# A change to a kernel

A Trainium2 kernel in raw Bass. Each change is traced through the code before it is run; then its result is given, and at the end why.

## The inputs

From the reference program:

~~~python
D_MODEL = 1024
BATCH = 1
SEQ = 256
DEPTH = 2
GRID_W = 64
CTX_LEN = 256
N_EVEN = (DEPTH + 1) // 2
N_ODD = DEPTH // 2
DN_ALPHA = (2 * DEPTH) ** 0.25
DN_BETA = (8 * DEPTH) ** -0.25
LN_EPS = 1e-6
D_FF = 2816
HY_W = D_MODEL // 2
HY_ORDER = 2
HY_IN = (HY_ORDER + 1) * HY_W
HY_EMB = 33
HY_FO = 64
HY_TARGET = 1e-2
HY_FAST = 0.3
HY_SLOW = 1.5
RW_W = D_MODEL - HY_W
RW_N = 64
RW_H = RW_W // RW_N
RW_DECAY_LORA = 64
RW_A_LORA = 64
RW_GATE_LORA = 128
RW_GN_EPS = 64e-5
RW_IN = 3 * RW_W + 2 * RW_DECAY_LORA + 2 * RW_A_LORA + RW_GATE_LORA
EV_IN = HY_IN + RW_IN
GLA_H = 4
GLA_DK = D_MODEL // 2
GLA_DV = D_MODEL
GLA_HK = GLA_DK // GLA_H
GLA_HV = GLA_DV // GLA_H
GLA_GATE_LORA = 16
GLA_NORMALIZER = 16.0
GLA_CHUNK = 64
GLA_EPS = 1e-5
OD_IN = 2 * GLA_DK + 2 * GLA_DV + 2 * GLA_GATE_LORA
kernel_name = "hyena_rwkv7_gla_prefix_trunk"
~~~

The reference program's inputs, by name, type and shape:

~~~text
x: float32 [1, 256, 1024]
c: float32 [1, 1024]
ctx: float32 [1, 256, 1024]
c_ctx: float32 [1024]
ada_w: float32 [2, 1024, 9216]
ada_b: float32 [2, 9216]
ln_g: float32 [2, 3, 1024]
ln_b: float32 [2, 3, 1024]
ffn_wg: float32 [2, 2, 1024, 2816]
ffn_wu: float32 [2, 2, 1024, 2816]
ffn_wd: float32 [2, 2, 2816, 1024]
ev_w_in: float32 [1, 1024, 3456]
ev_w_out: float32 [1, 1024, 1024]
hy_conv_w: float32 [1, 3, 1536]
hy_conv_b: float32 [1, 1536]
hy_f_w1: float32 [1, 33, 64]
hy_f_b1: float32 [1, 64]
hy_f_freq1: float32 [1, 64]
hy_f_w2: float32 [1, 64, 64]
hy_f_b2: float32 [1, 64]
hy_f_freq2: float32 [1, 64]
hy_f_w3: float32 [1, 64, 2048]
hy_skip: float32 [1, 2, 512]
rw_mu: float32 [1, 1920]
rw_w0: float32 [1, 2, 512]
rw_w_up: float32 [1, 2, 64, 512]
rw_a0: float32 [1, 2, 512]
rw_a_up: float32 [1, 2, 64, 512]
rw_g_up: float32 [1, 128, 512]
rw_k_k: float32 [1, 512]
rw_k_a: float32 [1, 512]
rw_r_k: float32 [1, 8, 64]
rw_gn_g: float32 [1, 512]
rw_gn_b: float32 [1, 512]
od_w_in: float32 [1, 1024, 3104]
od_w_out: float32 [1, 1024, 1024]
gla_g_up: float32 [1, 2, 16, 512]
gla_g_b: float32 [1, 2, 512]
gla_norm_g: float32 [1, 256]
~~~

## The kernel

This version passes the check below. Parts that the changes do not touch are left out, as marked.

~~~python
import math
from contextlib import ExitStack
import numpy as np
import concourse.bass as bass
from concourse import mybir
F32 = mybir.dt.float32
F32R = mybir.dt.float32r
U8 = mybir.dt.uint8
ALU = mybir.AluOpType
ACT = mybir.ActivationFunctionType
P = 128
D = 1024
# ... lines 13 to 23 left out
CT = HW // P
# ... lines 25 to 29 left out
HK, HV = 128, 256
# ... lines 31 to 41 left out
LEVELS = 7
# ... lines 43 to 49 left out
    at = 0
# ... lines 51 to 53 left out
    at = P
# ... lines 55 to 57 left out
    at = 2 * P
# ... lines 59 to 63 left out
M_UP, M_LO, M_STRICT, M_GLA = 0, LEVELS, 2 * LEVELS, 2 * LEVELS + 4
LANE_LEVELS = 4
LANE = 1 << LANE_LEVELS
PE_LEVELS = LEVELS - LANE_LEVELS
SQUARE = P * P + P
# ... lines 69 to 72 left out
    for lv in range(LEVELS):
# ... lines 74 to 138 left out
def program(nc, A, K, out):
    chunks, piece0, arrival, holder = plan()
    with ExitStack() as ctx:
        def sb(name, n, dt=F32, parts=P):
            return ctx.enter_context(nc.sbuf_tensor(name, [parts, n], dt))
        h_kept = nc.dram_tensor("h_kept", (P, KT * NT), F32).ap()
        strict_kept = nc.dram_tensor("strict_kept", (16 * SQUARE,), F32).ap()
        inverse_kept = nc.dram_tensor("inverse_kept", (32 * SQUARE,), F32).ap()
# ... lines 147 to 162 left out
        arena = sb("arena", ARENA)
# ... lines 164 to 174 left out
        psum = ctx.enter_context(nc.psum_tensor("psum", [P, 8, 512], F32))
# ... lines 176 to 186 left out
        bank = [psum[:, b, :] for b in range(8)]
# ... lines 188 to 191 left out
        def S(name):
            if name not in sems:
                sems[name] = ctx.enter_context(nc.semaphore(name))
            return sems[name]
# ... lines 196 to 216 left out
            def step(self):
                self.n += 1
                return 1
# ... lines 220 to 260 left out
        state = arena[:, 42496:43008].rearrange("p (d c v) -> p d c v", d=2, c=CT)
        gate, kk = arena[:, 22528:24576], arena[:, 16384:18432]
        ar = arena[:, 0:4096].rearrange("p (b d c a t) -> p b d c a t", b=2, d=2, c=CT, a=2)
        bk0 = [at.rearrange("p (d c t) -> p d c t", d=2, c=CT) for at in (arena[:, 18432:19456], h[:, 2048:3072])]
        bk1 = arena[:, 19456:20480].rearrange("p (d c t) -> p d c t", d=2, c=CT)
# ... lines 266 to 271 stand in the diff
            return strict_home(gi).rearrange("p (d h t) -> p d h t", d=2, h=4)
        lane_n, lane_v, lane_p = h[:, 3072:3328], h[:, 3328:3584], h[:, 3584:4096]
# ... lines 274 to 281 stand in the diff
            flat = ap[:, row * LANE + col:row * LANE + col + 1]
# ... lines 283 to 290 stand in the diff
        decays = [[at.rearrange("p (c t) -> p c t", c=CT) for at in (arena[:, 38912:39424], arena[:, 39424:39936],
                                                                      rs[:, 0:512])],
                  [at.rearrange("p (c t) -> p c t", c=CT) for at in (tmp[:, 0:512], tmp[:, 512:1024],
# ... lines 294 to 296 left out
        carry = small[:, 32:64].rearrange("p (d c n) -> p d c n", d=2, c=CT)
        g_up_late = zk[:, 0:512]
        w_out_first = big[:, 4096:4096 + SLOT]
        def blocks(ap, m, which):
            lead = " ".join("abc"[:len(ap.shape) - 2])
            return ap.rearrange(f"p {lead} (g s m) -> p {lead} g s m", s=2, m=m)[(slice(None),) * (len(ap.shape)) + (which,)]
# ... lines 303 to 337 left out
        def piece_src(phase, g, q):
# ... lines 339 to 347 left out
            v_ = s_[:, 0:KT * cols].rearrange("p (k n) -> p k n", k=KT)
# ... lines 349 to 394 left out
        def _(sp):
            def free(n):
                if holder[n]:
                    sp.wait_ge(S("chunk_split"), holder[n])
            def load_ada(g, c):
                w = A["ada_w"][g // 3].rearrange("(k p) n -> p k n", p=P)
                if g and (g, c) != (1, 0):
                    sp.wait_ge(S("ada_used"), AN * g + c)
                at = 3 * D * (g % 3) + AC * c
                sp.dma_start(ada_buf(g, c), w[:, :, at:at + AC]).then_inc(S(f"ada_in{c}"), 16)
            def load_up(phase, g, c0, c):
                l, i = g // 3, (g % 3) // 2
                n = chunks[phase, g][c]
                dst = slot(n).rearrange("p (a k f) -> p a k f", a=2, k=KT)
# ... lines 409 to 426 left out
            def load_ffn(g, first_):
# ... lines 428 to 435 left out
                if g == 0:
                    sp.wait_ge(S("filt_dft"), 2)
                elif g == 2:
                    sp.wait_ge(S("mixed"), CT)
# ... lines 440 to 468 left out
                down_b(1)
                down_b(2)
# ... lines 471 to 480 stand in the diff
                sp.wait_ge(S("nm_zero"), 2)
                for i in range(2):
                    sp.dma_start(square_rows(inverse_kept, 16 * i, 16), h[:, 0:2048].rearrange("p (q t) -> p q t", t=P))\
                        .then_inc(S("h_moves"), 16)
                sp.wait_ge(S("h_moves"), 48)
# ... lines 486 to 511 stand in the diff
                sp.dma_start(dst, src).then_inc(S(name), 16)
            load_filter("ld_mlp", zT, K["k_zT"])
            load_filter("ld_mlp", fw1, A["hy_f_w1"][0])
            for i, name in enumerate(("hy_f_b1", "hy_f_freq1", "hy_f_b2", "hy_f_freq2")):
# ... lines 516 to 525 left out
            sp.wait_ge(S("ada_used"), 3)
# ... lines 527 to 529 left out
            sp.wait_ge(S("ada_used"), 4)
            for g in range(SUBS):
                if g == 1:
                    load_cols("even_in", g, A["ev_w_in"][0], EVEN)
                    inverse_blocks()
                    sp.wait_ge(S("slots_b"), 12)
                    sp.dma_start(g_up_late, A["rw_g_up"][0]).then_inc(S("ld_lora"), 16)
                    take_back(7)
                    sp.wait_ge(S("slots_a"), 14)
                    load_cols("even_out", g, A["ev_w_out"][0], [(0, 512)], home=w_out_first)
                    sp.wait_ge(S("z_mm"), 2 * PE_LEVELS * 8)
                    sp.wait_ge(S("r_mm"), 24)
                    sp.wait_ge(S("bk_turned"), 16)
                    sp.dma_start(h[:, :], h_kept).then_inc(S("h_moves"), 16)
                    sp.wait_ge(S("os_mm"), 16)
# ... lines 545 to 550 left out
            for n, (q, b) in enumerate(((0, 0), (0, 1), (1, 0))):
                sp.wait_ge(S("rows_out"), (1, 2, 4)[n])
# ... lines 553 to 555 left out
            sp.wait_ge(S("stored"), 16 * 16)
        @block.scalar
        def _(act):
            def load(name, dst, src):
                act.dma_start(dst, src).then_inc(S(name), 16)
# ... lines 561 to 584 left out
            for b in range(4):
                src = A["ctx"] if b < 2 else A["x"]
# ... lines 587 to 597 left out
            for k in range(KT):
                act.wait_ge(S("tok_turned"), k + 1)
                act.activation(hv[:, k], bank[1 + k % TOK_RING], ACT.Copy).then_inc(S("h_ready"), 1)
            def ada_out(g):
                act.wait_ge(S("ada_used"), AN * (g + 1))
                act.activation(ada_rows(g), ada_bank(g)[:, 0:AC], ACT.Copy).then_inc(S("ada_row"), 1)
            def hi(phase, g, q):
                n, pc, src = piece_at(phase, g, q)[0], piece0[phase, g] + q, piece_src(phase, g, q)
# ... lines 606 to 625 left out
            def u_round(g):
                T0 = 0 if g < 5 else SEG
                act.wait_ge(S("mods"), g + 1)
                for k in range(KT):
                    if g:
                        act.wait_ge(S("normed"), KT * (g - 1) + k + 1)
                    for dst in (uhs, us) if k == 0 else (us,):
                        for s_ in range(2) if g < 5 else (1,):
                            ins = act.activation(dst[:, k, s_], hs[:, k, s_], ACT.Identity,
                                                 scale=modv[:, 24 * (g % 3) + 8 + k, s_:s_ + 1],
# ... lines 636 to 646 left out
            def ffn_silu(g):
                f = FFN.index(g)
                TN = NT if g < 5 else SEG
# ... lines 650 to 693 left out
            def even_mixer():
# ... lines 695 to 697 left out
                def turned(n):
                    if n == 0:
                        act.wait_ge(S("chunk_split"), chunks["even_in", 1][5] + 1)
                    act.wait_ge(S("hy_turned"), n + 1)
                    act.activation((vtok, x1tok)[n % 2][:, n // 2], bank[Z_RING + n % 2], ACT.Copy).then_inc(S("vtok"), 1)
                for i in range(ZT):
                    if i > ZT - KT:
                        turned(i - ZT + KT - 1)
                    if i == ZT - 1:
                        act.wait_ge(S("z_done"), 20)
                        for c in range(CT):
                            act.activation(sgw[0][:, c * NT:(c + 1) * NT], zk[:, c * NT:(c + 1) * NT], ACT.Square,
                                           scale=col("k_k", c)).then_inc(S("kk_sq"), 1)
# ... lines 711 to 723 left out
                act.activation(kk_rs, kk_rs, ACT.Exp, scale=-0.5).then_inc(S("kk_norm"), 1)
                act.activation(bigt[:, 26], bigt[:, 26], ACT.Sigmoid).then_inc(S("lora_in"), 1)
                tile_of = lambda ap, c: ap[:, c * NT:(c + 1) * NT]
                for n in range(8):
# ... lines 728 to 730 left out
                    for d in range(2):
                        dst = tile_of(sgw[d] if n < 4 else a_first if d == 0 else aa[1], c)
# ... lines 733 to 736 left out
                for d in range(2):
                    for c in range(CT):
                        act.activation(tile_of(bonus if d else kd[0], c), tile_of(aa[1] if d else a_first, c), ACT.Identity,
                                       scale=col("k_a", c), bias=one_ka[:, c:c + 1]).then_inc(S("kd_f"), 1)
                def v_out(b):
                    act.wait_ge(S("v_turned"), b + 1)
                    act.activation(vt[:, b], bank[SPARE[b]], ACT.Copy).then_inc(S("vt"), 1)
# ... lines 744 to 771 left out
                act.wait_ge(S("sums"), 1)
                act.activation(small[:, 96:128], small[:, 64:96], ACT.Exp, scale=-DECAY).then_inc(S("edec"), 1)
# ... lines 774 to 779 left out
                act.activation(aa[0], a_first, ACT.Copy).then_inc(S("rates"), 1)
                def z_out(gi, lv):
                    m = 1 << lv
                    for d in range(2):
                        act.wait_ge(S("z_mm"), 2 * (PE_LEVELS * gi + lv - LANE_LEVELS) + d + 1)
                        act.activation(blocks(zs[:, d].rearrange("p h t -> p (h t)"), m, d),
                                       blocks(bank[d], m, d), ACT.Copy).then_inc(S("zs"), 1)
                def right_side_out(gi):
                    act.wait_ge(S("x_mm"), gi + 1)
                    for e in range(2):
                        dst = xs[:, :, 0].rearrange("p d (c e) v -> p e d c v", e=2)[:, e]
                        act.activation(dst, bank[6 + e][:, 0:256].rearrange("p (d c v) -> p d c v", d=2, c=2), ACT.Copy)\
                           .then_inc(S("xs"), 1)
                def keys_out(j, d):
# ... lines 794 to 799 stand in the diff
                    j, hf = gi // 2, gi % 2
                    z_out(gi, 4)
# ... lines 802 to 804 left out
                    if hf == 0 and j < 3:
# ... lines 806 to 810 left out
                            out_hi(1, yhy[:, k], k, NT)
                    z_out(gi, 6)
# ... lines 813 to 818 stand in the diff
                            act.activation(gate[:, c * NT:(c + 1) * NT], bank[2 + c % 2], ACT.Copy)\
                               .then_inc(S("lora_out"), 1)
                right_side_out(7)
                act.wait_ge(S("os_mm"), 16)
# ... lines 823 to 833 left out
                for i in range(4):
                    at = slice(i * NT, (i + 1) * NT)
                    act.wait_ge(S("mix_ln"), i + 1)
                    act.activation(gn_rstd[:, at], gn_rstd[:, at], ACT.Exp, scale=-0.5).then_inc(S("gn_rstd"), 1)
# ... lines 838 to 842 left out
            def odd_mixer():
# ... lines 844 to 847 left out
                for i, (q, kind, j) in enumerate(OD_TILES):
# ... lines 849 to 867 left out
                    for d, at in enumerate(LG_EXP):
                        if (kind, j) == at:
                            act.wait_ge(S("z1_done"), i + 1)
                            act.activation(lga[d], lga[d], ACT.Exp, scale=-1.0).then_inc(S("lg_exp"), 1)
# ... lines 872 to 875 left out
                    for d, at in enumerate(LG_FACTORS):
                        if (kind, j) == at:
# ... lines 878 to 883 left out
                            act.activation(fl(kh[d]), fl(kh[d]), ACT.Exp, scale=-sign / GLA_N).then_inc(S("lat_exp"), 1)
                for n, q in enumerate(TURNS):
                    act.wait_ge(S("ko_turned"), n + 1)
                    dst = kot[n // 2][:, n % 2] if n < 4 else kht[(n - 4) // 2][:, n % 2]
                    act.activation(dst, bank[q], ACT.Copy).then_inc(S("kot"), 1)
                for n in range(3):
                    act.wait_ge(S("gs_mm"), n + 2)
                    for c in range(4):
                        for d in range(2):
                            act.activation(gst[:, d, n + 1, c], bank[4 * (n % 2) + 2 * d + c // 2]
                                           [:, (c % 2) * HV:(c % 2 + 1) * HV], ACT.Identity,
                                           scale=gpair[:, d, c, n:n + 1]).then_inc(S("gkv"), 1)
# ... lines 896 to 902 left out
                for i in range(2):
                    act.wait_ge(S("go_sum"), i + 1)
                    act.activation(grs[:, 2 * i:2 * i + 2].rearrange("p c t -> p (c t)"), bank[i], ACT.Ln,
                                   scale=1.0 / HV, bias=eps[:, 1:2]).then_inc(S("mix_ln"), 1)
# ... lines 907 to 937 left out
        def _(pe):
            def mm(dst, w, x, first_, last):
                return pe.matmul(dst, w, x, start=first_, stop=last, skip_group_check=True)
# ... lines 941 to 1000 left out
            def response_of(o):
# ... lines 1002 to 1006 left out
                for a in range(2):
                    st, en = a == 0, a == 1
# ... lines 1009 to 1098 left out
            def norm(g):
                TN = NT if g < 4 else SEG
# ... lines 1101 to 1126 left out
            def even_mixer():
# ... lines 1128 to 1217 left out
                def by_parts(lv, dst, w, x, k, r, n):
                    m = 1 << lv
                    for at in range(0, P, max(64, 2 * m)):
                        if m < 32:
                            ks = rs_ = ns = slice(at, at + 64)
                        else:
                            ks, rs_, ns = (slice(at + m * i, at + m * i + m) for i in (k, r, n))
                        ins = mm(dst[rs_, ns], w[ks, rs_], x[ks, ns], True, True)
                    return ins
                def strict(gi):
                    j, hf = gi // 2, gi % 2
                    if gi == 0:
                        pe.wait_ge(S("first_slots"), 4)
                        pe.wait_ge(S("hy_done"), 2)
                    elif hf == 0:
                        pe.wait_ge(S("slots_a"), 4 * j)
                        pe.wait_ge(S("slots_b"), 4 * j - 2)
                    else:
                        pe.wait_ge(S("a_done"), 2 * gi)
                    for d in range(2):
                        for cc in range(2):
                            for e, hp in enumerate(half_rows):
                                ins = mm(bank[(0 if j == 0 else 2) + e][:, (2 * d + cc) * P:(2 * d + cc + 1) * P],
                                         bk0[j % 2][hp, d, 2 * hf + cc], ar[hp, j % 2, d, 2 * hf + cc, 0], True, True)
                    ins.then_inc(S("a_mm"), 1)
                def rest(gi, r):
                    j, hf = gi // 2, gi % 2
# ... lines 1245 to 1251 stand in the diff
                    elif hf == 0:
                        pe.wait_ge(S("slots_a"), 4 * j + 2)
                        if r:
                            pe.wait_ge(S("slots_b"), 4 * j)
                    for cc in range(2):
                        c = 2 * hf + cc
                        if r:
                            d = r - 1
                            for e, hp in enumerate(half_rows):
# ... lines 1261 to 1283 left out
                def right_side(gi):
                    j, hf = gi // 2, gi % 2
                    pe.wait_ge(S("r_done"), 6 * gi + 6)
                    if gi >= 2:
                        pe.wait_ge(S("state_new"), gi - 1)
                    for d in range(2):
                        for cc in range(2):
                            c = 2 * hf + cc
                            dst = [bank[6 + e][:, (2 * d + cc) * 64:(2 * d + cc + 1) * 64] for e in range(2)]
                            for e, hp in enumerate(half_rows):
                                mm(dst[e], ar[hp, j % 2, d, c, 0], state[hp, d, c], True, False)
                            for e in range(2):
                                hh = 2 * cc + e
                                ins = mm(dst[e], nm[:, d, hh, 1], vt[:, chunk_of(d, j), vcol(gi, hh)], False, True)
                    ins.then_inc(S("x_mm"), 1)
                def solve(gi):
                    tu = tus[gi % 2]
                    pe.wait_ge(S("xs"), 2 * gi + 2)
# ... lines 1302 to 1308 stand in the diff
                    if hf == 0 and j < 3:
                        pe.wait_ge(S("bkt"), 4 * j + 4)
                    for d in range(2):
                        pe.wait_ge(S("sa"), 2 * gi + d + 1)
                        for cc in range(2):
                            c = 2 * hf + cc
                            heads = [(2 * cc + e, hp, bank[6 + d][hp]) for e, hp in enumerate(half_rows)]
                            v = [vt[:, chunk_of(d, j), vcol(gi, hh)] for hh, _, _ in heads]
                            out_ = [b[:, cc * P:(cc + 1) * P] for _, _, b in heads]
                            new = [b[:, 2 * P + cc * 64:2 * P + (cc + 1) * 64] for _, _, b in heads]
                            for e, (hh, _, _) in enumerate(heads):
                                mm(out_[e], xs[:, d, 1, hh], nm[:, d, hh, 0], True, False)
                            for e, (hh, _, _) in enumerate(heads):
                                mm(out_[e], v[e], nm[:, d, hh, 2], False, False)
                            for e, (_, hp, _) in enumerate(heads):
                                ins = mm(out_[e], state[hp, d, c], ar[hp, j % 2, d, c, 1], False, True)
                            if j < 3:
                                for e, (hh, _, _) in enumerate(heads):
                                    mm(new[e], bkt[:, d, 0, vcol(gi, hh)], xs[:, d, 1, hh], True, False)
                                for e, (hh, _, _) in enumerate(heads):
                                    ins = mm(new[e], bkt[:, d, 1, vcol(gi, hh)], v[e], False, True)
                        ins.then_inc(S("os_mm"), 1)
# ... lines 1331 to 1337 stand in the diff
                            pe.wait_ge(S("bkt"), 4 * (gi // 2) + 4)
                    for d in range(2):
# ... lines 1340 to 1346 stand in the diff
                    if lv == LANE_LEVELS and gi % 2 and gi < 7:
                        pe.wait_ge(S("a_done"), 2 * (gi + 3))
                    for d in range(2):
# ... lines 1350 to 1359 stand in the diff
                strict(1)
                pe.wait_ge(S("prepared"), 1)
# ... lines 1362 to 1367 left out
                for gi in range(8):
                    j, hf = gi // 2, gi % 2
# ... lines 1370 to 1377 left out
                        outputs(gi - 1)
                    widen(gi, 5)
# ... lines 1380 to 1391 stand in the diff
                        pe.wait_ge(S("bkt"), 4 * j + 2)
# ... lines 1393 to 1400 stand in the diff
                        gates(2)
# ... lines 1402 to 1408 stand in the diff
                    pe.wait_ge(S("gn_sq"), i + 1)
                    mm(bank[4 + i], blk[:, :], gn_sq[:, i * NT:(i + 1) * NT], True, True).then_inc(S("gn_var"), 1)
                project_out(1, "even_out", NT, 4)
            def odd_mixer():
                first_pair(4, "odd_in", bank[0:2], slice(0, NT), ("z1_psum", "z1_psum"))
                for i, (q, kind, j) in enumerate(OD_TILES):
# ... lines 1415 to 1430 left out
                    for k in range(KT):
                        st, en = k == 0, k == KT - 1
# ... lines 1433 to 1522 left out
        def _(ve):
# ... lines 1524 to 1534 left out
                ve.tensor_scalar(turns, pre, 1 / TWO_PI, MAGIC, ALU.mult, ALU.add).then_inc(S("ve_steps"), v.step())
                ve.wait_ge(S("ve_steps"), v.n)
                ve.tensor_scalar(turns, turns, MAGIC, None, ALU.subtract).then_inc(S("ve_steps"), v.step())
# ... lines 1538 to 1546 left out
                ve.tensor_copy(par[:, i * P:i * P + n], bank[0][:, i * P:i * P + n]).then_inc(S("ve_steps"), v.step())
# ... lines 1548 to 1552 left out
            ve.tensor_scalar(cfv[:, 12:27, 0], mu, 0.5, None, ALU.mult).then_inc(S("ve_steps"), v.step())
            ve.tensor_scalar(cfv[:, 12:27, 2], mu, 0.5, None, ALU.mult).then_inc(S("ve_steps"), v.step())
            ve.tensor_scalar(cfv[:, 12:27, 1], mu, -1.0, 1.0, ALU.mult, ALU.add).then_inc(S("ve_steps"), v.step())
# ... lines 1556 to 1558 left out
                ve.tensor_scalar(scale_b, scale_b, 1.0, None, ALU.add).then_inc(S("ve_steps"), v.step())
# ... lines 1560 to 1571 left out
                ve.tensor_copy(sc2[:, :, 2 * AN - 1], sgc[:, 0:8]).then_inc(S("ve_steps"), v.step())
                ve.tensor_copy(sc2[:, :, 2 * AN - 2], sgc[:, 8:16]).then_inc(S("ve_steps"), v.step())
# ... lines 1574 to 1591 left out
                    ve.tensor_tensor(m[:, 0:8], m[:, 0:8], shift_b, ALU.add).then_inc(S("ve_steps"), v.step())
# ... lines 1593 to 1610 left out
                ve.tensor_tensor(tap_m[o], taps[o][:, 0], taps[o][:, 1], ALU.subtract).then_inc(S("ve_steps"), v.step())
# ... lines 1612 to 1623 left out
            def ffn_gate(g):
                f = FFN.index(g)
                TN = NT if g < 5 else SEG
# ... lines 1627 to 1654 left out
            def norm(g):
                T0, TN = (0, NT) if g < 4 else (SEG, SEG)
                first_, mean, mean_sq = (b[:, 0:TN] for b in stat_banks(g))
# ... lines 1658 to 1728 left out
            def even_mixer():
# ... lines 1730 to 1755 left out
                        ve.tensor_tensor(ft[0], re, kre, ALU.mult).then_inc(S("ve_steps"), v.step())
                        ve.tensor_tensor(ft[1], im, kim, ALU.mult).then_inc(S("ve_steps"), v.step())
                        ve.wait_ge(S("ve_steps"), v.n)
                        ve.tensor_tensor(yf[:, s, i], ft[0], ft[1], ALU.subtract).then_inc(S("ve_steps"), v.step())
                        ve.wait_ge(S("ve_steps"), v.n)
                        ve.tensor_tensor(ft[0], re, kim, ALU.mult).then_inc(S("ve_steps"), v.step())
                        ve.tensor_tensor(im, im, kre2, ALU.mult).then_inc(S("ve_steps"), v.step())
# ... lines 1763 to 1811 left out
                    ve.tensor_tensor(chunks, chunks, hb, ALU.subtract).then_inc(S("ve_steps"), v.step())
                ve.wait_ge(S("ve_steps"), v.n)
                ve.sem_inc(S("sums"), 1)
# ... lines 1815 to 1828 left out
                def take_strict(gi):
                    ve.wait_ge(S("a_mm"), gi + 1)
                    mk = mask_of[:, :, 0].unsqueeze(2).to_broadcast([P, 2, 2, P])
                    dst = strict_home(gi).rearrange("p (d c e t) -> p d c e t", d=2, c=2, e=2)
# ... lines 1833 to 1842 left out
                    ve.tensor_tensor(tile_of(zv, c), bank[SPARE[c]], tile_of(zv, c), ALU.mult).then_inc(S("ve_steps"), v.step())
# ... lines 1844 to 1855 left out
                def take_rest(gi, r):
                    ve.wait_ge(S("r_mm"), 3 * gi + r + 1)
                    for e in range(2):
                        src = bank[6 + e].rearrange("p (c a t) -> p c a t", c=2, a=2)
                        if r:
                            mk = mask_of[:, r - 1].unsqueeze(1).to_broadcast([P, 2, 2, P])
                            ve.copy_predicated(nm_of[:, r - 1, :, e, 1:3], mk, src).then_inc(S("r_done"), 1)
                        else:
                            mk = mask_of[:, :, 1].unsqueeze(2).to_broadcast([P, 2, 2, P])
                            ve.copy_predicated(nm_of[:, :, :, e, 0], mk, src).then_inc(S("r_done"), 1)
                def double(gi, lv):
                    m, tu = 1 << lv, tus[gi % 2]
                    for d in range(2):
                        um, tm = (M_UP, M_LO) if d == 0 else (M_LO, M_UP)
                        mask = lambda k, which: blocks(maskv[:, k + lv], m, which).unsqueeze(1)\
                            .to_broadcast([P, 4, 64 // m, m])
                        wide = lambda ap, which: blocks(ap.rearrange("p (h t) -> p h t", h=4), m, which)
# ... lines 1873 to 1884 stand in the diff
                        ve.wait_ge(S("sa_mm"), 2 * gi + d + 1)
                        ve.tensor_copy(xs[:, d, 1].rearrange("p h v -> p (h v)"), bank[6 + d][:, 0:256])\
# ... lines 1887 to 1910 stand in the diff
                        ve.tensor_reduce(out_, lane_p[:, 0:q * m ** 3].rearrange("p (q i j k) -> p q i j k", q=q, i=m, j=m),
                                         mybir.AxisListType.X, ALU.add).then_inc(S("ve_steps"), v.step())
                        ve.wait_ge(S("ve_steps"), v.n)
                    def products(m, left, right):
                        n = m ** 3
                        for q in range(LANE // (2 * m)):
                            at = 2 * m * q
# ... lines 1918 to 1923 stand in the diff
                        ve.tensor_tensor(p_, b_(lane_n, 0, 2, "qr"), b_(lane_v, 2, 3, "q-"), ALU.mult)                            .then_inc(S("ve_steps"), v.step())
                        ve.wait_ge(S("ve_steps"), v.n)
                        ve.tensor_tensor(b_(lane_n, 0, 3, "qr"), b_(lane_n, 0, 3, "qr"), p_, ALU.add)                            .then_inc(S("ve_steps"), v.step())
                        ve.wait_ge(S("ve_steps"), v.n)
                        ve.tensor_tensor(p_, b_(lane_n, 1, 2, "qc"), b_(lane_v, 0, 1, "q-"), ALU.mult)                            .then_inc(S("ve_steps"), v.step())
                        ve.wait_ge(S("ve_steps"), v.n)
# ... lines 1930 to 1961 stand in the diff
                    if gi:
                        take_rest(gi, 0)
# ... lines 1964 to 1966 left out
                            out_lo(1, yhy[:, k], k, NT)
                    if hf == 0 and j < 3:
# ... lines 1969 to 1982 stand in the diff
                    ve.scalar_tensor_tensor(out=o, in0=bank[c], scalar=-1 / 64.0, in1=o, op0=ALU.mult, op1=ALU.add)\
                        .then_inc(S("gn_centred"), 1)
                ve.wait_ge(S("gn_centred"), 4)
                for c in range(CT):
# ... lines 1987 to 1991 left out
                    ve.scalar_tensor_tensor(out=o, in0=o, scalar=col("gn_b", c), in1=tile_of(zv, c),
                                            op0=ALU.add, op1=ALU.add).then_inc(S("ve_steps"), v.step())
# ... lines 1994 to 1999 left out
            def odd_mixer():
# ... lines 2001 to 2011 left out
                    ve.tensor_tensor(lgb[d], lgb[d], lga[d], ALU.subtract).then_inc(S("ve_steps"), v.step())
# ... lines 2013 to 2021 left out
                        ve.tensor_tensor(kout[0], tot, gcs[0][:, :, 0:SEG], ALU.subtract).then_inc(S("ve_steps"), v.step())
# ... lines 2023 to 2038 left out
                    ve.tensor_tensor(kout[d], kout[d], gk[:, :, 0:SEG], ALU.mult).then_inc(S("ve_steps"), v.step())
                    ve.tensor_tensor(kh[d], gk[:, :, SEG:NT], kh[d], ALU.mult).then_inc(S("ve_steps"), v.step())
# ... lines 2041 to 2066 left out
                ve.tensor_tensor(pm[:, 0], pm[:, 0], pm[:, 1], ALU.add).then_inc(S("pm"), 1)
# ... lines 2068 to 2078 left out
                    ve.tensor_tensor(pair_(go), bank[4 + c], pair_(gog), ALU.mult).then_inc(S("ve_steps"), v.step())
# ... lines 2080 to 2104 left out
        def _(pool):
            def remainder(phase, g, q):
                pc, src = piece0[phase, g] + q, piece_src(phase, g, q)
# ... lines 2108 to 2217 left out
def kernel(**inputs):
# ... lines 2219 to 2222 left out
    for name, value in inputs.items():
        arr = np.ascontiguousarray(value)
        arrays["in_" + name] = arr
        A[name] = nc.dram_tensor("in_" + name, arr.shape, mybir.dt.from_np(arr.dtype), kind="ExternalInput").ap()
# ... lines 2227 to 2233 left out
~~~

## The check

Each version is built for the chip and then run in the instruction-level simulator with its race detector on. The run must end, and the outputs must be finite and agree with the reference within bounds. A version can fail by a data race, a semaphore race, a deadlock, NaN or inf, wrong values, a read of memory that it has not written, or a refusal by the build. The simulator fills memory that was never written with NaN and refuses most reads of bytes that still belong to an earlier tile.

## Change 1, to the kernel above

~~~diff
--- before.py
+++ after.py
@@ -266,6 +266,8 @@
         bkt = arena[:, 4096:6144].rearrange("p (d a c) -> p d a c", d=2, a=2)
         nm = arena[:, 6144:9216].rearrange("p (d h a t) -> p d h a t", d=2, h=4, a=3)
         nm_of = arena[:, 6144:9216].rearrange("p (d c e a t) -> p d c e a t", d=2, c=2, e=2, a=3)
+        def taken(groups):
+            return 2 * groups + 2 * min(groups, 6)
         def strict_home(gi):
             return arena[:, 9216:10240] if gi % 2 == 0 else h[:, gi // 2 % 2 * 1024:(gi // 2 % 2 + 1) * 1024]
         def strict_of(gi):
@@ -274,8 +276,8 @@
         def square_rows(kept, first_, n):
             return kept[first_ * SQUARE:(first_ + n) * SQUARE].rearrange("(q x) -> q x", q=n)[:, 0:P * P]\
                 .rearrange("q (p t) -> p q t", t=P)
-        def square_blocks(kept, first_):
-            v_ = kept[first_ * SQUARE:(first_ + 8) * SQUARE].rearrange("(l x) -> l x", l=64)
+        def square_blocks(kept, first_, n):
+            v_ = kept[first_ * SQUARE:(first_ + n) * SQUARE].rearrange("(l x) -> l x", l=8 * n)
             return v_[:, 0:LANE * P].rearrange("l (r t) -> l r t", t=P)[:, :, 0:LANE]
         def lane_block(ap, m, row, col, order):
             step = {"q": 2 * m * (LANE + 1), "r": LANE, "c": 1, "-": 0}
@@ -283,8 +285,9 @@
             count = {"q": LANE // (2 * m)}
             return bass.AP(tensor=flat.tensor, offset=flat.offset,
                            ap=[flat.ap[0]] + [[step[o], count.get(o, m)] for o in order])
-        tus = [at.rearrange("p (d a h t) -> p d a h t", d=2, a=2, h=4)
-               for at in (arena[:, 10240:12288], arena[:, 43008:45056])]
+        tu_homes = (arena[:, 10240:12288], arena[:, 43008:45056])
+        tus = [at.rearrange("p (k d h t) -> p d k h t", k=2, d=2, h=4)
+               for at in tu_homes]
         zs = arena[:, 12288:13312].rearrange("p (d h t) -> p d h t", d=2, h=4)
         xs = arena[:, 13312:14336].rearrange("p (d a h v) -> p d a h v", d=2, a=2, h=4)
         vt = arena[:, 14336:16384].rearrange("p (b c) -> p b c", b=4)
@@ -471,10 +474,8 @@
             def take_back(gi):
                 if gi >= 2:
                     sp.wait_ge(S("sa_mm"), 2 * (gi - 1))
-                dst = tus[gi % 2].rearrange("p d a h t -> p (d a) (h t)")
-                for i in range(4):
-                    src = square_rows(inverse_kept, 8 * i + 4 * (gi % 2), 4)
-                    sp.dma_start(dst[:, i].rearrange("p (h t) -> p h t", t=P), src).then_inc(S(f"tu_in{gi % 2}"), 16)
+                dst = tu_homes[gi % 2].rearrange("p (q t) -> p q t", t=P)
+                sp.dma_start(dst, square_rows(inverse_kept, 16 * (gi % 2), 16)).then_inc(S(f"tu_in{gi % 2}"), 16)
             def inverse_blocks():
                 sp.wait_ge(S("h_ready"), 2 * KT)
                 sp.dma_start(h_kept, h[:, :]).then_inc(S("h_moves"), 16)
@@ -486,26 +487,23 @@
                 for j in range(4):
                     for gi in (2 * j, 2 * j + 1):
                         sp.wait_ge(S("a_done"), 2 * gi + 2)
-                        for d in range(2):
-                            sp.dma_start(square_rows(strict_kept, 8 * d + 4 * (gi % 2), 4), strict_of(gi)[:, d])\
+                        sp.dma_start(square_rows(strict_kept, 8 * (gi % 2), 8),
+                                     strict_home(gi).rearrange("p (q t) -> p q t", t=P)).then_inc(S("lane_moves"), 16)
+                    sp.wait_ge(S("lane_moves"), 128 * j + 32)
+                    for dst in (lane_n, lane_p[:, 0:256]):
+                        sp.dma_start(dst.rearrange("l (r c) -> l r c", c=LANE), square_blocks(strict_kept, 0, 16))\
+                            .then_inc(S("lane_moves"), 16)
+                    sp.wait_ge(S("lanes"), j + 1)
+                    for hf in range(2):
+                        if j:
+                            sp.wait_ge(S(f"tu_in{hf}"), 16 * j)
+                        for k, src in enumerate((lane_v, lane_p[:, 0:256])):
+                            sp.dma_start(square_blocks(inverse_kept, 16 * hf + 8 * k, 8),
+                                         src[64 * hf:64 * hf + 64].rearrange("l (r c) -> l r c", c=LANE))\
                                 .then_inc(S("lane_moves"), 16)
-                    sp.wait_ge(S("lane_moves"), 160 * j + 64)
-                    for d, dst in enumerate((lane_n, lane_p[:, 0:256])):
-                        sp.dma_start(dst[64 * d:64 * d + 64].rearrange("l (r c) -> l r c", c=LANE),
-                                     square_blocks(strict_kept, 8 * d)).then_inc(S("lane_moves"), 16)
-                    sp.wait_ge(S("lanes"), j + 1)
-                    if j:
-                        sp.wait_ge(S("tu_in0"), 64 * j)
-                        sp.wait_ge(S("tu_in1"), 64 * j)
-                    for d in range(2):
-                        for turned, src in enumerate((lane_v, lane_p[:, 0:256])):
-                            sp.dma_start(square_blocks(inverse_kept, 16 * d + 8 * ((1 - d) ^ turned)),
-                                         src[64 * d:64 * d + 64].rearrange("l (r c) -> l r c", c=LANE))\
-                                .then_inc(S("lane_moves"), 16)
-                    sp.wait_ge(S("lane_moves"), 160 * (j + 1))
-                    take_back(2 * j)
-                    if j < 3:
-                        take_back(2 * j + 1)
+                        sp.wait_ge(S("lane_moves"), 128 * j + 96 + 32 * hf)
+                        if 2 * j + hf < 7:
+                            take_back(2 * j + hf)
             EVEN = [(512 * c, min(512, ZT * P - 512 * c)) for c in range(7)]
             ODD = [(512, 512), (2048, 128), (0, 512), (1024, 512), (1536, 512), (2080, 512), (2592, 512)]
             def load_filter(name, dst, src):
@@ -794,6 +792,13 @@
                     for q in range(2):
                         act.wait_ge(S("bk_turned"), 4 * j + 2 * (1 - d) + q + 1)
                         act.activation(bkt[:, d, q], bank[4 * d + q], ACT.Copy).then_inc(S("bkt"), 1)
+                def state_out(gi):
+                    for d in range(2):
+                        act.wait_ge(S("o_add"), taken(gi) + 2 * d + 1)
+                        for c in (2 * (gi % 2), 2 * (gi % 2) + 1):
+                            ins = act.activation(state[:, d, c], state[:, d, c], ACT.Copy,
+                                                 scale=carry[:, d, c, gi // 2:gi // 2 + 1])
+                    ins.then_inc(S("state_new"), 1)
                 keys_out(0, 1)
                 keys_out(0, 0)
                 for gi in range(8):
@@ -813,6 +818,8 @@
                     if hf == 0 and gi:
                         keys_out(j, 1)
                         keys_out(j, 0)
+                    if 0 < gi < 7:
+                        state_out(gi - 1)
                     if gi == 7:
                         for c in range(CT):
                             act.wait_ge(S("lora_psum"), 16 + c + 1)
@@ -1245,7 +1252,7 @@
                     if r:
                         pe.wait_ge(S("r_done"), 6 * gi + 2 * r)
                     elif gi:
-                        pe.wait_ge(S("o_add"), 2 * gi)
+                        pe.wait_ge(S("o_add"), taken(gi))
                     if gi == 0:
                         pe.wait_ge(S("slots_a"), 2)
                         pe.wait_ge(S("first_slots"), 6 if r else 4)
@@ -1302,7 +1309,7 @@
                     for d in range(2):
                         pe.wait_ge(S("tu"), 2 * (2 * (gi * PE_LEVELS + PE_LEVELS - 1) + d + 1))
                         for hh in range(4):
-                            ins = mm(bank[6 + d][:, hh * 64:(hh + 1) * 64], tu[:, d, 1, hh], xs[:, d, 0, hh], True, True)
+                            ins = mm(bank[6 + d][:, hh * 64:(hh + 1) * 64], tu[:, d, d, hh], xs[:, d, 0, hh], True, True)
                         ins.then_inc(S("sa_mm"), 1)
                 def outputs(gi):
                     j, hf = gi // 2, gi % 2
@@ -1331,7 +1338,7 @@
                 def widen_z(gi, lv):
                     tu, ns = tus[gi % 2], strict_of(gi)
                     if lv == LANE_LEVELS:
-                        pe.wait_ge(S(f"tu_in{gi % 2}"), 64 * (gi // 2 + 1))
+                        pe.wait_ge(S(f"tu_in{gi % 2}"), 16 * (gi // 2 + 1))
                         if gi == 0:
                             pe.wait_ge(S("a_done"), 4)
                         if gi < 2 or gi % 2:
@@ -1340,7 +1347,7 @@
                         if lv > LANE_LEVELS:
                             pe.wait_ge(S("tu"), 2 * (2 * (gi * PE_LEVELS + lv - 1 - LANE_LEVELS) + d + 1))
                         for hh in range(4):
-                            ins = by_parts(lv, bank[d][:, hh * P:(hh + 1) * P], ns[:, d, hh], tu[:, d, 0, hh], d, 1 - d, d)
+                            ins = by_parts(lv, bank[d][:, hh * P:(hh + 1) * P], ns[:, d, hh], tu[:, d, 1 - d, hh], d, 1 - d, d)
                         ins.then_inc(S("z_mm"), 1)
                 def widen(gi, lv):
                     tu = tus[gi % 2]
@@ -1350,10 +1357,10 @@
                         pe.wait_ge(S("zs"), 2 * (gi * PE_LEVELS + lv - LANE_LEVELS) + d + 1)
                         if lv < LEVELS - 1:
                             for hh in range(4):
-                                by_parts(lv, bank[2 + d][:, hh * P:(hh + 1) * P], tu[:, d, 1, hh], zs[:, d, hh],
+                                by_parts(lv, bank[2 + d][:, hh * P:(hh + 1) * P], tu[:, d, d, hh], zs[:, d, hh],
                                          1 - d, 1 - d, d)
                         for hh in range(4):
-                            ins = by_parts(lv, bank[4 + d][:, hh * P:(hh + 1) * P], zs[:, d, hh], tu[:, d, 1, hh],
+                            ins = by_parts(lv, bank[4 + d][:, hh * P:(hh + 1) * P], zs[:, d, hh], tu[:, d, d, hh],
                                            1 - d, d, 1 - d)
                         ins.then_inc(S("d_mm"), 1)
                 strict(0)
@@ -1380,12 +1387,14 @@
                     if gi:
                         rest(gi, 0)
                     widen_z(gi, 6)
+                    if hf == 0 and j < 3:
+                        strict(gi + 2)
                     if gi and hf == 0:
                         turn_keys(j, 1)
-                    if hf == 0 and j < 3:
-                        strict(gi + 2)
                     if gi:
                         rest(gi, 1)
+                    if hf == 0 and j < 3:
+                        strict(gi + 3)
                     if gi and hf == 0:
                         pe.wait_ge(S("zs"), 2 * PE_LEVELS * (gi + 1))
                         turn_keys(j, 0)
@@ -1393,8 +1402,6 @@
                     if gi == 7:
                         gates(0)
                     widen(gi, 6)
-                    if hf == 0 and j < 3:
-                        strict(gi + 3)
                     if gi:
                         rest(gi, 2)
                     if gi == 7:
@@ -1402,7 +1409,7 @@
                 right_side(7)
                 solve(7)
                 outputs(7)
-                pe.wait_ge(S("o_add"), 16)
+                pe.wait_ge(S("o_add"), taken(8))
                 for i in range(4):
                     mm(bank[i], blk[:, :], oacc[:, i * NT:(i + 1) * NT], True, True).then_inc(S("gn_mean"), 1)
                 for i in range(4):
@@ -1873,12 +1880,12 @@
                         ve.wait_ge(S("d_mm"), 2 * (gi * PE_LEVELS + lv - LANE_LEVELS) + d + 1)
                         usrc = wide(bank[4 + d], 1 - d)
                         if lv < LEVELS - 1:
-                            ve.copy_predicated(blocks(tu[:, d, 0], m, d), mask(tm, d), wide(bank[2 + d], d))\
+                            ve.copy_predicated(blocks(tu[:, d, 1 - d], m, d), mask(tm, d), wide(bank[2 + d], d))\
                                 .then_inc(S("tu"), 1)
-                            ve.copy_predicated(blocks(tu[:, d, 1], m, 1 - d), mask(um, 1 - d), usrc)\
+                            ve.copy_predicated(blocks(tu[:, d, d], m, 1 - d), mask(um, 1 - d), usrc)\
                                 .then_inc(S("tu"), 1)
                         else:
-                            ve.copy_predicated(blocks(tu[:, d, 1], m, 1 - d), mask(um, 1 - d), usrc)\
+                            ve.copy_predicated(blocks(tu[:, d, d], m, 1 - d), mask(um, 1 - d), usrc)\
                                 .then_inc(S("tu"), 2)
                 def take_solution(gi):
                     for d in range(2):
@@ -1887,24 +1894,20 @@
                             .then_inc(S("sa"), 1)
                 def take_outputs(gi):
                     j, hf = gi // 2, gi % 2
-                    ve.wait_ge(S("os_mm"), 2 * gi + 2)
-                    if j < 3:
-                        st = state[:, :, 2 * hf:2 * hf + 2]
-                        ve.tensor_tensor(st, st, psum[:, 6:8, 2 * P:3 * P].rearrange("p d (c v) -> p d c v", c=2), ALU.add)\
-                            .then_inc(S("ve_steps"), v.step())
-                        ve.wait_ge(S("ve_steps"), v.n)
-                        for d in range(2):
-                            ed = carry[:, d, 2 * hf:2 * hf + 2, j].unsqueeze(2).to_broadcast([P, 2, 64])
-                            ins = ve.tensor_tensor(st[:, d], st[:, d], ed, ALU.mult)
-                        ins.then_inc(S("state_new"), 1)
                     for d in range(2):
+                        ve.wait_ge(S("os_mm"), 2 * gi + d + 1)
+                        if j < 3:
+                            st = state[:, d, 2 * hf:2 * hf + 2]
+                            ve.tensor_tensor(st, st, bank[6 + d][:, 2 * P:3 * P].rearrange("p (c v) -> p c v", c=2), ALU.add)\
+                                .then_inc(S("o_add"), 1)
                         dst = three(oacc)[:, 2 * hf:2 * hf + 2, chunk_of(d, j) * P:(chunk_of(d, j) + 1) * P]
                         src = bank[6 + d][:, 0:2 * P].rearrange("p (c t) -> p c t", c=2)
                         if j % 2 == 0:
                             ve.tensor_copy(dst, src).then_inc(S("o_add"), 1)
                         else:
                             ve.tensor_tensor(dst, dst, src, ALU.add).then_inc(S("o_add"), 1)
-                def lane_inverses(j):
+                turned = lambda ap: ap.rearrange("p (r c) -> p c r", c=LANE)
+                def lane_level(m):
                     def sums(out_, m):
                         q = LANE // (2 * m)
                         ve.wait_ge(S("ve_steps"), v.n)
@@ -1918,6 +1921,11 @@
                             ve.tensor_tensor(lane_p[:, q * n:(q + 1) * n].rearrange("p (i j k) -> p i j k", i=m, j=m),
                                              lane_block(left[0], m, at + left[1], at + left[2], "r-c"),
                                              lane_block(right[0], m, at + right[1], at + right[2], "-cr"), ALU.mult)                                .then_inc(S("ve_steps"), v.step())
+                    products(m, (lane_n, 0, m), (lane_v, m, m))
+                    sums(lane_block(lane_n, m, 0, 0, "qrc"), m)
+                    products(m, (lane_v, 0, 0), (lane_n, 0, 0))
+                    sums(lane_block(lane_v, m, 0, m, "qrc"), m)
+                def lane_pairs(j):
                     def pairs():
                         b_ = lambda ap, row, col_, order: lane_block(ap, 2, row, col_, order)
                         p_ = lane_p[:, 0:8].rearrange("p (q r) -> p q r", r=2)
@@ -1930,32 +1938,35 @@
                         ve.tensor_tensor(b_(lane_v, 0, 2, "qc"), b_(lane_n, 0, 2, "qc"), p_, ALU.add)                            .then_inc(S("ve_steps"), v.step())
                         ve.tensor_copy(b_(lane_v, 1, 2, "qc"), b_(lane_n, 1, 2, "qc")).then_inc(S("ve_steps"), v.step())
                         ve.wait_ge(S("ve_steps"), v.n)
-                    ve.wait_ge(S("lane_moves"), 160 * j + 96)
-                    turned = lambda ap: ap.rearrange("p (r c) -> p c r", c=LANE)
-                    ve.tensor_copy(lane_n[64:128].rearrange("p (r c) -> p r c", c=LANE), turned(lane_p[64:128, 0:256]))\
-                        .then_inc(S("ve_steps"), v.step())
+                    ve.wait_ge(S("lane_moves"), 128 * j + 64)
+                    for at in (32, 96):
+                        ve.tensor_copy(lane_n[at:at + 32].rearrange("p (r c) -> p r c", c=LANE), turned(lane_p[at:at + 32, 0:256]))\
+                            .then_inc(S("ve_steps"), v.step())
                     ve.wait_ge(S("ve_steps"), v.n)
                     ve.tensor_copy(lane_block(lane_v, 1, 0, 1, "q"), lane_block(lane_n, 1, 0, 1, "q"))\
                         .then_inc(S("ve_steps"), v.step())
                     ve.wait_ge(S("ve_steps"), v.n)
                     pairs()
-                    for m in (4, 8):
-                        products(m, (lane_n, 0, m), (lane_v, m, m))
-                        sums(lane_block(lane_n, m, 0, 0, "qrc"), m)
-                        products(m, (lane_v, 0, 0), (lane_n, 0, 0))
-                        sums(lane_block(lane_v, m, 0, m, "qrc"), m)
+                def lanes_out():
                     ve.tensor_copy(lane_p[:, 0:256].rearrange("p (r c) -> p r c", c=LANE), turned(lane_v))\
                         .then_inc(S("lanes"), 1)
                 for r in range(3):
                     take_rest(0, r)
-                lane_inverses(0)
+                lane_pairs(0)
+                lane_level(4)
+                lane_level(8)
+                lanes_out()
                 for gi in range(8):
                     j, hf = gi // 2, gi % 2
+                    if hf and j < 3:
+                        lane_pairs(j + 1)
+                        lane_level(4)
                     double(gi, 4)
                     if gi:
                         take_solution(gi - 1)
                     if hf and j < 3:
-                        lane_inverses(j + 1)
+                        lane_level(8)
+                        lanes_out()
                     if gi:
                         take_outputs(gi - 1)
                     double(gi, 5)
@@ -1969,14 +1980,14 @@
                         take_strict(gi + 2)
                     if gi:
                         take_rest(gi, 1)
-                    double(gi, 6)
                     if hf == 0 and j < 3:
                         take_strict(gi + 3)
+                    double(gi, 6)
                     if gi:
                         take_rest(gi, 2)
                 take_solution(7)
                 take_outputs(7)
-                ve.wait_ge(S("o_add"), 16)
+                ve.wait_ge(S("o_add"), taken(8))
                 for c in range(CT):
                     ve.wait_ge(S("gn_mean"), c + 1)
                     o = tile_of(oacc, c)
~~~

### Trace

1. Hunks in order.
   - `taken(groups)`: a new count for `o_add`.
   - `square_blocks`: takes `n`.
   - `tus`: laid out `(k d h t)`, viewed `[d, k]`.
   - `take_back`: one DMA of 16 squares, `tu_in` +16.
   - `inverse_blocks`: squares regrouped by half, `lane_moves` 128 per round.
   - ACT gains `state_out`, which reads `carry`, rescales `state` and increments `state_new`.
   - PE waits move to `taken(...)` and 16s; `tu` indices become `d` and `1 - d`; `strict(gi+2)` and `strict(gi+3)` move earlier.
   - VE: `take_outputs` is split per direction, `lane_inverses` is split into `lane_pairs`, `lane_level` and `lanes_out`, and `take_strict(gi+3)` moves before `double(gi, 6)`.

2. `o_add`. For gi < 6 each d increments twice (state add, then output); for gi 6 and 7 once. Groups 0..5 give 4 each, 24 in all; the last two give 2 each, total 28. `taken(8)` = 16 + 12 = 28, `taken(1)` = 4, `taken(7)` = 14 + 12 = 26. `rest(gi, 0)` rewrites banks 6 and 7 after all reads of group gi-1. Equal in every printed wait.

3. `state_out(gi)` waits `taken(gi) + 2*d + 1`. For gi = 0 that is 1 and 3: the first and third increments are the state adds of d = 0 and d = 1. For gi = 5, `taken(5)` = 20, so 21 and 23, also the adds. It is called with 0..5, so `state_new` ends at 6; `right_side(7)` asks for `gi - 1` = 6. Closed.

4. Can the early state add of d = 0 disturb PE? It waits `os_mm` 2*gi+1, incremented on the last d = 0 matmul; PE then works on bank 7 and `state[hp, 1, c]`, while VE reads bank 6 and writes `state[:, 0, ...]`. The Trainium skill says matmuls complete in program order. Then ACT rescales the `c` pair of parity gi, while `right_side(gi+1)` reads the other pair and `right_side(gi+2)` waits `state_new` gi+1. VE's add for gi+2 follows `os_mm` of gi+2, which lies behind that wait. Ordered.

5. Operands of the new activation: input and output `state[:, d, c]`, `[P, 64]` in SBUF, with scale `carry[:, d, c, j:j+1]`, `[P, 1]`. The old code used the same entry broadcast. The ScalarE page allows scale as a `[128,1]` pointer operand. The function is `ACT.Copy`, where the printed pointer-scale calls use `ACT.Identity`; the skill notes Copy has its own operand handling but states no ban on a pointer scale. The writer of `carry` is left out. The old VE read came in `take_outputs(0)`; ACT's read now follows `o_add` from that same place in VE's stream. A residual risk remains in Copy's handling.

6. Lane numbering. One block is SQUARE/8 = 16512/8 = 2064 = 16*128+16 elements, so lane l of a square is its l-th diagonal block. Squares are now `8*hf + 4*d + h`, so d = 1 occupies squares 4..7 and 12..15, lanes 32..63 and 96..127. The transposing copies run for `at in (32, 96)` with 32 partitions: exactly those lanes, input and output in the same quadrant. Both `lane_n` and `lane_p[:, 0:256]` are loaded in full from 16 squares, 128 lanes, so the source bytes exist.

7. Does the new k match the old a? Old: `8 * ((1 - d) ^ turned)`; d = 0 put unturned in a = 1 and turned in 0, while d = 1 put unturned in 0 and turned in 1. New k is turned, so a = 1 is k = d and a = 0 is k = 1-d. All uses agree: `solve` and `widen` use `tu[:, d, d]`, `widen_z` uses `tu[:, d, 1 - d]`, and `double` writes M_LO/M_UP in the same pairing. The store goes to square `16*hf + 8*k + 4*d + h`; `take_back` reads 16 squares from `16*hf` into `(q t)`, q = 8k+4d+h, which is `(k d h t)`. Indices match.

8. `lane_moves`: 2 stores, 2 loads, 2+2 stores, 8 × 16 = 128. Round 0: waits at 32, VE at 64, then 96 and 128. Round 3: 416, 448, 480, 512. Every stage is fully drained before the next issue on this semaphore, so the DMA page's warning about two transfers sharing a count does not bite. `tu_in`: round j waits 16*j before overwriting that half of `inverse_kept`; j = 3, hf = 1 needs 48 from take_backs 1, 3, 5. `take_back(7)` is the later explicit call, skipped here by `< 7`. `widen_z(7, 4)` needs 64. No mixed count.

9. Could VE deadlock now that `lane_pairs(j+1)` precedes `double(gi, 4)` for gi = 2j+1? With gi = 1 it needs `lane_moves` 192, so SP must see `a_done` 8. Those come from `take_strict(2)` and `take_strict(3)` in VE's iteration 0. SP must also have passed `take_back(1)`, which has no `sa_mm` wait. With gi = 3, `take_back(3)` waits `sa_mm` 4, from `solve(1)`. The PE lines holding that call are left out, but the printed `outputs(gi - 1)` stands before `widen(gi, 5)` and needs `solve(gi-1)`, so `solve(1)` falls in iteration 2. VE supplied `double(2, 4)` there. gi = 5 is alike. No cycle.

10. Split lane work: `lane_level(4)` ends inside `sums` with `ve.wait_ge(S("ve_steps"), v.n)`, so `lane_level(8)` after `take_solution` reads settled `lane_n` and `lane_v`. Products use 2*64 = 128, then 512 columns of `lane_p`, its full width. `lanes_out` overwrites `lane_p` after the last reduction has completed. The next round's loads wait for SP's stores, and VE's next writes wait on 128*j+64. Closed.

11. Moved `strict`. `strict(gi+2)` for even gi writes banks 2 and 3; the last reader of those is `double(gi, 5)`, covered by the `tu` waits of `widen_z(gi, 6)`. `take_strict(gi+2)` overwrites the single even home, last read by `widen_z(gi, 6)`, ahead of it on PE. `strict(gi+3)` waits `a_done` 2*(gi+3), exactly the total after `take_strict(gi+2)`. `widen(gi, 6)` uses only banks 4 and 5; the turned keys occupy 4, 5 and 0, 1. VE order (rest 0, strict gi+2, rest 1, strict gi+3, double 6, rest 2) follows PE's issue order, so neither blocks the other.

12. Does `strict(gi+2)` before `turn_keys(j, 1)` starve? It waits `slots_a` and `slots_b` of j+1; their producer is left out. `bk0` and `ar` alternate by j, and the `4*j - 2` count asks for only part of a round, so nothing printed ties those increments to the later transpose.

13. ACT: `state_out(gi-1)` follows `z_out(gi, 6)` and `keys_out`. Its `o_add` comes from `take_outputs(gi-1)`, before `double(gi, 5)`, so already behind what `z_out(gi, 6)` needed. No block.

14. Every count, layout and reordering closes on printed lines. The riskiest new access is ACT's in-place rescale of `state`, closed by `act.wait_ge(S("o_add"), taken(gi) + 2 * d + 1)` and by the `state_new` wait in `right_side`. What remains is the pointer scale under `ACT.Copy` and the unprinted slot producer. The forecast is a pass.

Verdict before the run: it passes the check (chance of passing: 82 in 100).

### Result

The version failed with a data race.

~~~text
PsumBankConflict: PSUM bank conflict (core 0): PE WRITE(psum) and the earlier DVE READ(psum) both use PSUM bank 4, partitions 0-31, and nothing orders them: the earlier instruction is DVE instruction #422 and engine PE is only synchronized with DVE instructions through #421.
Prior Instruction I-15487 : DVE CopyPredicated out=[dt.float32@arena_set+10304:[[45568, 128], [128, 4], [1, 64]]] in=[dt.uint8@masks_set+832:[[2560, 128], [0, 4], [1, 64]], dt.float32@psum_set+2112:[[4096, 128], [128, 4], [1, 64]]]  update:S[tu]+=2
Current Instruction I-6124 :  PE Matmult out=[dt.float32@psum_set+2048:[[4096, 64], [1, 64]]] in=[dt.float32@arena_set+43008:[[45568, 64], [1, 64]], dt.float32@arena_set+12288:[[45568, 64], [1, 64]]] start_tensor_calc=True stop_tensor_calc=True tile_size=(64, 64) tile_position=(0, 0) 
~~~

## Trying a fix

The message names a PE matmult into bank 4 (`psum_set+2048`), reading `arena_set+43008` and `arena_set+12288`: `widen(1, 4)`, d = 0. The unordered DVE #422 reads bank 4 at 2112, writes `tus[0]` and adds 2 to `tu`: `double(0, 6)`, d = 0. At level 4 `widen` has no `tu` wait, only `a_done` 8. `take_strict(3)` raised that after `double(0, 6)`; the moved `take_strict(gi + 3)` now raises it before, so it covers DVE only through #421. Groups 3 and 5 lose the same cover. The repair must wait for the previous group's last bank reads. A group adds 12 to `tu`, so banks 4 and 5 are free at 12*gi-2 and 12*gi. Waiting inside `widen` keeps the earlier strict work.

~~~diff
--- before.py
+++ after.py
@@ -1355,4 +1355,6 @@
                         pe.wait_ge(S("a_done"), 2 * (gi + 3))
                     for d in range(2):
+                        if lv == LANE_LEVELS and gi:
+                            pe.wait_ge(S("tu"), 2 * (2 * (gi * PE_LEVELS - 1) + d + 1))
                         pe.wait_ge(S("zs"), 2 * (gi * PE_LEVELS + lv - LANE_LEVELS) + d + 1)
                         if lv < LEVELS - 1:
~~~

For group 1 the waits are 10 and 12, exactly the totals after the two level-6 copies of `double(0, 6)`. Those copies need only `widen(0, 6)`, earlier on PE, and VE issues them before `double(1, 4)`, so no cycle forms. The `a_done` wait still protects banks 2 and 3. No space or increment changes. The remaining risk is a second fault in later groups that this race hid, such as a bank use in left-out lines or the new `state_out`. Chance of passing: 85 in 100.

The patched version passed the check.

The run confirms that the `tu` wait in `widen` closes the race; the patched version was not run on a chip. The cause's "only `a_done` 8" is false: the printed `pe.wait_ge(S("zs"), ...)` stands there too, though it does not cover the read. The calls of `widen(gi, 4)` are left out, so that `widen(0, 6)` stands earlier on PE than `widen(1, 4)` is not shown by a printed line; the run ended without a deadlock. "Groups 3 and 5 lose the same cover" holds for `a_done` alone. There `right_side(gi - 1)` waits `r_done` 6*gi, and VE reaches that count only in `take_rest(gi - 1, 2)`, after `double(gi - 1, 6)`. If that call stands before `widen(gi, 4)`, which the left-out lines would show, those groups are still ordered. Groups 2, 4, 6 and 7 never had the `a_done` wait. The wait is asked of every group from 1 on, so it may be needed only for group 1; no run tested groups 3 and 5 alone. The moved `strict` calls stay.

## Why change 1 failed

The rule comes from the message: PE may write a PSUM bank only when something orders that write after DVE's earlier read of the same bank and quadrant. Before the change the order for group 1 came as a side effect of `a_done`: VE ran `double(0, 6)` before `take_strict(3)`, so a wait that counts the strict copies out of banks 2 and 3 covered the reads of banks 4 and 5 as well.

A chip could be harmed (not run). The Trainium skill's PSUM page says a TensorE write and a VectorE read in one bank and quadrant at once raise `PSUM_COLLISION`, even at disjoint columns, and colliding reads mostly return wrong data.

The trace in hindsight. Step 11 failed. It checked the moved `strict` calls against banks 2 and 3 and the strict home, and closed with "`widen(gi, 6)` uses only banks 4 and 5" and "neither blocks the other". That VE order was tested only for deadlock. The step looked at `a_done` only as the wait of `strict(gi+3)`, not as the wait in `widen`.

The printed context `if lv == LANE_LEVELS and gi % 2 and gi < 7` with `pe.wait_ge(S("a_done"), 2 * (gi + 3))` stands before the level-4 writes of `bank[4 + d]`. The step should have asked which reads that wait used to cover, and which other wait reaches them. For gi = 1, `right_side(0)` wants only `r_done` 6, which the `take_rest(0, r)` calls before the loop supply.

Step 14's "Every count, layout and reordering closes on printed lines" is therefore false. The pointer scale under `ACT.Copy`, left as a risk in steps 5 and 14, and the `strict(gi + 2)` order questioned in step 12 both stand in the patched version, which passed. Step 5's remark that the printed pointer-scale calls use `ACT.Identity` passes over the `ACT.Square` call with `scale=col("k_k", c)`, without bearing on this fault.

To carry over. When an incrementing instruction is moved earlier on its engine, list every wait on that semaphore, and for each one check which instructions it used to cover that no longer precede the increment, PSUM bank reads included, and whether another wait still orders them where an order is needed.
